# A change to a kernel

A Trainium2 kernel in Tile for eight cores. Each change is traced through the code before it is run; then its result is given, and at the end why.

## The inputs

From the reference program:

~~~python
D_MODEL = 2048
BATCH = 1
SEQ = 256
DEPTH = 2
PLE_DIM = 256
MIX_WIDTH = D_MODEL
DN_WIDTH = MIX_WIDTH // 2
HG_WIDTH = MIX_WIDTH - DN_WIDTH
DN_HEAD_DIM = 128
DN_HEADS = DN_WIDTH // DN_HEAD_DIM
HG_HEAD_DIM = 128
HG_HEADS = HG_WIDTH // HG_HEAD_DIM
CONV_WIDTH = 4
DN_CHUNK = 64
HG_CHUNK = 64
NORM_EPS = 1e-6
L2_EPS = 1e-6
SPLITS = (3 * DN_WIDTH, DN_WIDTH, DN_HEADS, DN_HEADS, HG_WIDTH, HG_WIDTH, HG_WIDTH, HG_WIDTH)
IN_WIDTH = sum(SPLITS)
kernel_name = "hybrid_gdn_hgrn2_parallel_heads"
_drawn_inputs = setup_float32
def setup_float32(seed: int = 0) -> dict:
    key = jax.random.key(0)
    ks = jax.random.split(key, 16)
    f32 = jnp.float32
    x = jax.random.normal(ks[0], (BATCH, SEQ, D_MODEL), f32)
    p = jax.random.normal(ks[1], (DEPTH, BATCH, SEQ, PLE_DIM), f32)
    norm_w = 1.0 + 0.02 * jax.random.normal(ks[2], (DEPTH, D_MODEL), f32)
    w_in = jax.random.normal(ks[3], (DEPTH, D_MODEL, IN_WIDTH), f32) * D_MODEL ** -0.5
    dn_conv_w = jax.random.normal(ks[4], (DEPTH, CONV_WIDTH, 3 * DN_WIDTH), f32) * CONV_WIDTH ** -0.5
    dn_A_log = jnp.log(jax.random.uniform(ks[5], (DEPTH, DN_HEADS), f32, 1.0, 16.0))
    dt = jnp.exp(jax.random.uniform(ks[6], (DEPTH, DN_HEADS), f32, np.log(1e-3), np.log(1e-1)))
    dn_dt_bias = dt + jnp.log(-jnp.expm1(-dt))
    dn_norm_w = 1.0 + 0.02 * jax.random.normal(ks[7], (DEPTH, DN_HEAD_DIM), f32)
    hg_lb_logits = 0.5 * jax.random.normal(ks[8], (DEPTH, HG_WIDTH), f32)
    hg_norm_w = 1.0 + 0.02 * jax.random.normal(ks[9], (DEPTH, HG_HEAD_DIM), f32)
    w_out = jax.random.normal(ks[10], (DEPTH, MIX_WIDTH, D_MODEL), f32) * MIX_WIDTH ** -0.5
    w_ple_up = jax.random.normal(ks[11], (DEPTH, PLE_DIM, D_MODEL), f32) * PLE_DIM ** -0.5
    w_ple_gate = jax.random.normal(ks[12], (DEPTH, D_MODEL, D_MODEL), f32) * D_MODEL ** -0.5
    final_norm_w = 1.0 + 0.02 * jax.random.normal(ks[13], (D_MODEL,), f32)
    return {"x": x, "p": p, "norm_w": norm_w, "w_in": w_in, "dn_conv_w": dn_conv_w,
            "dn_A_log": dn_A_log, "dn_dt_bias": dn_dt_bias, "dn_norm_w": dn_norm_w,
            "hg_lb_logits": hg_lb_logits, "hg_norm_w": hg_norm_w, "w_out": w_out,
            "w_ple_up": w_ple_up, "w_ple_gate": w_ple_gate, "final_norm_w": final_norm_w}
def setup_float32(seed=0):
    import zlib
    import numpy as np
    out = dict(_drawn_inputs(seed))
    spreads = {}
    factors = {'norm_w': 2.826,
     'dn_norm_w': 6.296,
     'hg_lb_logits': 3.452,
     'hg_norm_w': 6.043,
     'final_norm_w': 2.774}
    for name, (base, spread) in spreads.items():
        noise = np.random.default_rng([zlib.crc32(name.encode()), seed]).standard_normal(out[name].shape)
        drawn = base * np.exp(spread * noise) if base else spread * noise
        out[name] = __import__('jax').numpy.asarray(drawn.astype(out[name].dtype))
    for name, factor in factors.items():
        out[name] = (out[name] * factor).astype(out[name].dtype)
    return out
def setup_inputs():
    return {k: jnp.asarray(v).astype(jnp.bfloat16) for k, v in setup_float32(0).items()}
~~~

## The kernel

This version passes the check below. Parts that the changes do not touch are left out, as marked.

~~~python
from concourse import mybir
import concourse.bass as bass
import contextlib
F32 = mybir.dt.float32
BF = mybir.dt.bfloat16
I32 = mybir.dt.int32
ALU = mybir.AluOpType
ACT = mybir.ActivationFunctionType
ALL = ("core_a", "core_b", "hbm")
GROUPS = [list(range(8))]
EPS = 1e-6
SYNC = mybir.DependencyInfo(mybir.DependencyClass.Sync, mybir.DependencyReason.DATA)
def input_shard_spec():
# ... lines 14 to 20 left out
        "final_norm_w": (ALL,),
# ... lines 22 to 27 stand in the diff
class Thread:
    def __init__(self, gen, prio, t):
        self.gen, self.prio, self.t, self.req = gen, prio, t, None
class Sched:
# ... lines 32 to 35 left out
    def add(self, gen, prio=5, t=0.0):
        th = Thread(gen, prio, t)
        self.threads.append(th)
        self.step(th, None)
# ... lines 40 to 58 left out
    def run(self):
        while self.threads:
# ... lines 61 to 99 left out
            e0 = first.req[0]
            s, _, th = min((c for c in cand if c[2].req[0] == e0 and c[0] <= s0 + 0.2), key=lambda c: (c[1], c[0]))
            tok = None
            if len(th.req) > 2 and th.req[2] is not None:
# ... lines 104 to 110 stand in the diff
    ins = {k_: v_[tuple(slice(None) for _ in v_.shape)] for k_, v_ in ins.items()}
# ... lines 112 to 118 stand in the diff
def build(tc, nc, ins, out, es):
    V, S, G, T = nc.vector, nc.scalar, nc.gpsimd, nc.tensor
    cst = es.enter_context(tc.sbuf_pool(name="cst", bufs=1))
    wp = es.enter_context(tc.sbuf_pool(name="wp", bufs=1))
# ... lines 123 to 133 stand in the diff
    xs = sb.tile([128, 2, 2048], BF, name="xs", tag="b8a")
    x_ap = ins["x"][0].rearrange("(t p) d -> p t d", p=128)
    for t in range(2):
        nc.scalar.dma_start(out=xs[:, t, :], in_=x_ap[:, t, :])
# ... lines 138 to 146 left out
    def load_block(l, nm, half=None):
        ks = HALF[half]
        if nm in ("hf", "hi"):
# ... lines 150 to 157 left out
    def load_wide(which, l):
        src = ins["w_out" if which == "wo" else "w_ple_gate"]
# ... lines 160 to 163 left out
    def load_p(l):
        a = nc.sync.dma_start(out=pin[:, l, :, :], in_=ins["p"][l, 0].rearrange("(t p) d -> p t d", p=128))
        wu[l] = wp.tile([128, 2, 256], BF, name=f"wu{l}")
        b = nc.sync.dma_start(out=wu[l][:], in_=ins["w_ple_up"][l].rearrange("(k p) n -> p k n", p=128))
        return [a, b]
    def after(dmas, what):
        for d in dmas:
            tc.add_manual_dep(d.ins, what.ins.name, SYNC, reason="bulk load behind exchange")
# ... lines 172 to 185 left out
    for nm in ("q", "hf", "hi", "hq", "v", "hz", "z"):
        load_block(0, nm)
# ... lines 188 to 193 stand in the diff
        out=wba[1][:], in_=ins["w_in"][1, bass.ds(pid * 256, 256), 4096:4112].rearrange("(c p) n -> p c n", p=128)
    )
    fnw = sb.tile([128, 256], BF, name="fnw")
    ARR0 = {"k": 8.6, "ba": 9.7, "q": 13.5, "fi": 19.3, "hq": 22.2, "v": 25.1, "hz": 28.0, "z": 30.9}
# ... lines 198 to 201 left out
    one_c, eps_c, eps128_c = cc_[:, 0:1], cc_[:, 1:2], cc_[:, 2:3]
    ones_bf = cst.tile([128, 128], BF, name="ones_bf")
# ... lines 204 to 211 stand in the diff
    G.iota(si[:], pattern=[[0, 128]], base=0, channel_multiplier=1)
    idf = cst.tile([128, 128], F32, name="idf")
    V.tensor_tensor(idf[:], ri[:], si[:], op=ALU.is_equal)
    lm = cst.tile([128, 8, 128], BF, name="lm")
    V.tensor_copy(lm[:, 7, :], idf[:])
    idb = lm[:, 7, :]
# ... lines 218 to 226 left out
    for nm in ("k", "q", "v"):
        xpads[nm] = wk.tile([128, 260], BF, name=f"xpad{nm}")
        V.memset(xpads[nm][:, 0:3], 0.0)
    ss0 = sb.tile([128, 2], F32, name="ss0")
    sqj = sb.tile([128, 2048], BF, name="sqj", tag="Am")
# ... lines 232 to 253 stand in the diff
        yield ("at", 2.2)
        tok = yield ("P", 0.1, "i")
        nps = pi.tile([128, 16], BF, name="nps", tag="i")
        T.transpose(nps[:], vec[0:16, :], lm[0:16, 7, 0:16])
# ... lines 258 to 293 stand in the diff
            V.tensor_tensor(
                hT0[:, 4 * q : 4 * q + 4, t * 128 : (t + 1) * 128], tp[:],
                nw0[:, 4 * q : 4 * q + 4].unsqueeze(2).to_broadcast([128, 4, 128]), op=ALU.mult,
# ... lines 297 to 301 left out
    def t_vc():
        yield ("at", 8.8)
        tok = yield ("P", 0.1, "c")
        vps = pc.tile([128, 48], BF, name="vps", tag="c")
        T.transpose(vps[:], vec[:], lm[0:48, 7, 0:48])
        yield ("V", 0.12)
# ... lines 308 to 328 stand in the diff
        yield ("V", 0.14)
        V.tensor_tensor(caus[:], ge[:, 0, :], idb, op=ALU.add)
        yield ("f", ev_lm)
    def t_cm():
# ... lines 333 to 347 stand in the diff
        yield ("f", ev_cm)
    def t_sc():
        m16 = cst.tile([128, 128], I32, name="m16")
# ... lines 351 to 385 left out
        tok = yield ("P", 0.3, "c")
# ... lines 387 to 391 left out
    def t_res():
        yield ("at", 33.0)
        for c in range(2):
            tok = yield ("P", 0.2, "c")
            tp = pc.tile([128, 256], BF, name="tpx", tag="c")
# ... lines 397 to 403 left out
    def layer(l):
        w = W[l]
        E = {}
        def ev(n):
# ... lines 408 to 415 stand in the diff
            evx = X["evx"]
            hk = [evx[:, k % 2, k // 2, :] for k in range(16)]
            rbc = sb.tile([128, 256], F32, name="rbc1")
            rcol = sb.tile([128, 2], F32, name="rcol1")
# ... lines 420 to 428 left out
        A = ctxA.__enter__()
        trig = {}
        def send(cc, slot, dst, src, key, delay=2.9, repeat="R p f -> S p R f"):
            inc = cc.remote_dma_broadcast_einops(dst, src, remote_sem=cc.sems[slot], repeat=repeat)
            trig[key] = cc.last_trigger
            cc.wait_inc(cc.sems[slot], inc, acquire=[dst])
        def t_proj():
            blocks = ["k", "ba", "q", "fi", "hq", "v", "hz", "z"]
            first = []
            for nm in blocks:
                if nm == "ba" and l == 1:
                    continue
                if l == 0:
                    yield ("at", ARR0[nm])
                else:
                    yield ("w", X["arr"][nm])
# ... lines 445 to 455 stand in the diff
                        g, e = kgroups[1]
                        yield ("w", e)
# ... lines 458 to 474 stand in the diff
                            )
# ... lines 476 to 496 stand in the diff
                return t_conv(nm, ps, tok)
# ... lines 498 to 500 left out
        def sigm(src, nm, tok=None, out=None):
            e = wk.tile([128, 256], F32, name=f"e_{nm}")
            yield ("A", 0.3)
# ... lines 504 to 511 stand in the diff
            S.activation(out, e[:], ACT.Exp, scale=-1.0)
# ... lines 513 to 517 left out
        At = wk.tile([128, 384], BF, name="At")
        Pt = wk.tile([128, 384], BF, name="Pt")
        vt = wk.tile([128, 2, 128], BF, name="vt")
        Xf = [None, None]
# ... lines 522 to 529 stand in the diff
            cp = pc.tile([128, 256], F32, name="cp", tag="c")
# ... lines 531 to 534 left out
            sg = wk.tile([128, 256], BF, name=f"s_{nm}")
# ... lines 536 to 569 left out
            xn = kn if nm == "k" else qn
# ... lines 571 to 573 left out
            if nm == "q":
# ... lines 575 to 579 left out
                yield ("w", ev("Dc"))
# ... lines 581 to 590 stand in the diff
                nr = 16
# ... lines 592 to 600 stand in the diff
                yield ("A", 0.31)
                S.activation(rbc[:], rbc[:], ACT.Exp, scale=-0.5)
# ... lines 603 to 618 stand in the diff
                yield ("V", 0.2)
                V.scalar_tensor_tensor(
                    jk2[:], rbc[:, t * 128 : (t + 1) * 128], 1.0, idf[:], op0=ALU.mult, op1=ALU.mult,
# ... lines 622 to 631 stand in the diff
            S.activation(ab[:], bas[:, 1, :], ACT.Abs, bias=dt_c)
            yield ("A", 0.31)
            S.activation(ab[:], ab[:], ACT.Exp, scale=-1.0)
            yield ("A", 0.4)
            S.activation(ab[:], ab[:], ACT.Ln, bias=one_c)
# ... lines 637 to 642 stand in the diff
            yield ("V", 0.6)
            V.tensor_tensor_scan(Sc[:], cc_[:, 0:1].to_broadcast([128, 256]), ab[:], 0.0, op0=ALU.mult, op1=ALU.add)
            scol = wk.tile([128, 2], F32, name="scol")
            for t in range(2):
                jk = wk.tile([128, 128], F32, name="jk")
                yield ("V", 0.2)
                V.scalar_tensor_tensor(
                    jk[:], Sc[:, t * 128 : (t + 1) * 128], 1.0, idf[:], op0=ALU.mult, op1=ALU.mult,
                    accum_out=scol[:, t : t + 1],
                )
            De = wk.tile([128, 384], F32, name="De")
            yield ("V", 0.26)
            V.tensor_scalar(De[:, 0:256], Sc[:], scol[:, 0:1], 0.0, op0=ALU.subtract, op1=ALU.max)
            yield ("V", 0.2)
            V.tensor_scalar(De[:, 256:384], Sc[:, 128:256], scol[:, 1:2], 0.0, op0=ALU.subtract, op1=ALU.max)
            yield ("A", 0.5)
            S.activation(Dc[:], De[:], ACT.Exp, scale=nexpA[:, l : l + 1])
            yield ("w", ev_lm)
            yield ("V", 0.14)
            V.tensor_tensor(Dc[:, 0:128], Dc[:, 0:128], caus[:], op=ALU.mult)
            yield ("V", 0.14)
            V.tensor_tensor(Dc[:, 256:384], Dc[:, 256:384], caus[:], op=ALU.mult)
            yield ("f", ev("Dc"))
        def t_at():
# ... lines 667 to 676 left out
            V.tensor_tensor(At[:], kkp[:], Dc[:], op=ALU.mult)
# ... lines 678 to 689 stand in the diff
            T.matmul(tps[:], BT[:, 0, :], idb, start=True, stop=True)
            XY = w2.tile([128, 2, 128], BF, name=f"XY{t}")
            yield ("V", 0.2)
            V.tensor_tensor(XY[:, 0, :], idb, tps[:], op=ALU.subtract)
            yield ("f", tok)
# ... lines 695 to 700 stand in the diff
                Tm = wk.tile([128, 128], BF, name=f"Tm{t}")
                yield ("A", 0.16)
                S.activation(Tm[:], tps[:], ACT.Copy)
# ... lines 704 to 720 left out
        ef = wk.tile([128, 2, 128], F32, name="ef")
        hv = wk.tile([128, 2, 128], BF, name="hv")
        nrc = wk.tile([128, 2], F32, name="nrc")
        hkk = wk.tile([128, 2, 128], BF, name="hkk")
        hq = wk.tile([128, 2, 128], BF, name="hq")
        EK = sb.tile([128, 2, 2, 8, 128], BF, name="EK", tag="b8a")
        EE, Kx = EK[:, 0], EK[:, 1]
        Qx = sb.tile([128, 2, 8, 128], BF, name="Qx", tag="Qx")
# ... lines 729 to 747 stand in the diff
            yield ("f", ev("nrc"))
        def t_hf():
            yield ("V", 0.2)
            V.tensor_scalar(ef[:], ef[:], 1e18, None, op0=ALU.min)
            l1 = wk.tile([128, 2, 128], F32, name="l1")
# ... lines 753 to 760 left out
            if l == 1:
                yield ("V", 0.34)
                V.tensor_tensor(ef[:], ef[:], lbb[:].unsqueeze(1).to_broadcast([128, 2, 128]), op=ALU.mult)
                l2 = wk.tile([128, 2, 128], F32, name="l2", tag="sgf")
# ... lines 765 to 775 stand in the diff
                    yield ("go", t_ep(t, half), 2)
            tok = yield ("P", 0.13, "c")
            ktp = pc.tile([128, 2, 128], BF, name="ktp", tag="c")
# ... lines 779 to 783 left out
            else:
                S.activation(hkk[:], ktp[:], ACT.Copy, scale=lbp[:, 0:1])
            yield ("f", tok, ev("hkk"))
# ... lines 787 to 796 stand in the diff
            left[f"E{t}"] -= 1
            if left[f"E{t}"] == 0:
                yield ("f", ev(f"E{t}"))
# ... lines 800 to 802 left out
                V.tensor_tensor(
                    Kx[:, t], EE[:, t], hkk[:, t, :].unsqueeze(1).to_broadcast([128, 8, 128]), op=ALU.mult
# ... lines 805 to 819 stand in the diff
            yield ("V", 0.6)
            V.tensor_tensor(
                Qx[:, t], EE[:, t], hq[:, t, :].unsqueeze(1).to_broadcast([128, 8, 128]), op=ALU.mult
# ... lines 823 to 849 left out
        def t_oh():
# ... lines 851 to 856 left out
            for i in range(8):
                T.matmul(oh[:, 128:256], hv[:, 1, :], Am[:, 1, i, :], start=i == 0, stop=False)
            T.matmul(oh[:, 128:256], hv[:, 0, :], Ax[:], start=False, stop=True)
            yield from t_tail(oh, tok, "h", pg, "g")
# ... lines 861 to 876 stand in the diff
            yield ("A", 0.31)
            S.activation(sq[:], o[:], ACT.Square)
# ... lines 879 to 896 left out
            if which == "h":
                send(A, 0, evyb[:], y[:], "yb")
                yield ("fd", ev("yb"), 2.6)
                if l == 0:
                    after([load_block(1, "k", 0), load_block(1, "k", 1)], trig["yb"])
# ... lines 902 to 909 stand in the diff
# ... lines 910 to 935 left out
# ... lines 936 to 943 stand in the diff
                for t in range(2):
                    T.transpose(tp[:, t * 128 : (t + 1) * 128], pin[:, l, t, kk * 128 : (kk + 1) * 128], idb)
# ... lines 946 to 948 left out
            for c in range(2):
                cs = slice(c * 128, (c + 1) * 128)
                tok = yield ("P", 0.25, "c")
                ups_ = pc.tile([128, 256], F32, name="upp", tag="c")
                for kk in range(2):
                    if l == 0:
                        T.matmul(ups_[:], wu[l][:, kk, cs], pT[:, l, kk, :], start=kk == 0, stop=kk == 1)
# ... lines 956 to 976 stand in the diff
                cs = slice(c * 128, (c + 1) * 128)
# ... lines 978 to 984 stand in the diff
            hb = wk.tile([128, 256], BF, name=f"hb{c}")
            if l == 0:
                yield ("w", ev_h0)
# ... lines 988 to 997 left out
            V.tensor_tensor(h1[:, c, :], ps[:], h[:, c, :], op=ALU.add)
            yield ("f", tok, ev(f"hh{c}"))
        B = {}
# ... lines 1001 to 1007 stand in the diff
                B["z"] = [sb.tile([128, 8, 258], BF, name=f"evz{t}") for t in range(2)]
# ... lines 1009 to 1025 stand in the diff
                        T.matmul(ps[:], evh[0][:, R, cs], wg[l][:, 2 * R, :], start=R == 0, stop=False)
            yield ("w", ev("h1"))
            for c in range(2):
                cs = slice(c * 128, (c + 1) * 128)
# ... lines 1030 to 1036 stand in the diff
                        T.matmul(ps[:], evh[1][:, R, cs], wg[l][:, 2 * R + 1, :], start=False, stop=R == 7)
                yield ("go", (t_x if l == 0 else t_fin)(c, ps, tok), 0)
# ... lines 1039 to 1044 left out
            hws = [wk.tile([128, 256], BF, name=f"hw{c}") for c in range(2)]
# ... lines 1046 to 1051 stand in the diff
            S.activation(upw[:, c, :], uph[:, c, :], ACT.Copy, scale=nw_c)
# ... lines 1053 to 1059 stand in the diff
            V.tensor_tensor(m_[:], th[:], upw[:, c, :], op=ALU.mult)
            yield ("V", 0.34)
            V.tensor_tensor(hws[c][:], m_[:], huw[:, c, :], op=ALU.add)
# ... lines 1063 to 1071 left out
        def t_b():
            yield ("w", ev("sq0"), ev("sq1"))
            tok = yield ("P", 0.5, "c")
            bss = pc.tile([16, 512], F32, name="bss", tag="c")
            for c in range(2):
# ... lines 1077 to 1083 stand in the diff
            send(B["cc"], 2, X["evb"][:], bsl[:], "b", repeat="R p f -> S (R p) f")
# ... lines 1085 to 1094 left out
        if l == 1:
            hu = sb.tile([128, 2, 256], F32, name="hut")
            of = sb.tile([128, 2, 8, 256], BF, name="of", tag="b8b")
        def t_hu():
            yield ("w", ev("hh0"), ev("hh1"))
            for t in range(2):
                tok = yield ("P", 0.3, "c")
# ... lines 1102 to 1114 stand in the diff
            V.tensor_tensor(m_[:], th[:], uph[:, t, :], op=ALU.mult)
            yield ("V", 0.34)
            V.tensor_tensor(m_[:], m_[:], hu[:, t, :], op=ALU.add)
# ... lines 1118 to 1143 left out
        def t_fin_a(t, evz, sst):
# ... lines 1145 to 1148 left out
                out=out[0, t * 128 : (t + 1) * 128, :], in_=of[:, t].rearrange("p r n -> p (r n)")
# ... lines 1150 to 1156 stand in the diff
            sch.add(t_vc(), 1)
            sch.add(t_sc(), 4)
            sch.add(t_lm(), 4)
            sch.add(t_cm(), 6)
            sch.add(t_res(), 8)
        t0 = 0.0
# ... lines 1163 to 1171 left out
        for t in range(2):
            for half in range(2):
                sch.add(t_am(t, half), 2, t0)
        sch.add(t_ax(), 2, t0)
# ... lines 1176 to 1181 stand in the diff
                sch.add(t_pre(c), 3, t0)
            sch.add(t_b(), 1, t0)
# ... lines 1184 to 1191 left out
~~~

## The check

Each version is built for the chip and then run in the instruction-level simulator with its race detector on. The run must end, and the outputs must be finite and agree with the reference within bounds. A version can fail by a data race, a semaphore race, a deadlock, NaN or inf, wrong values, a read of memory that it has not written, or a refusal by the build. The simulator fills memory that was never written with NaN and refuses most reads of bytes that still belong to an earlier tile. Tile gives a tile its slot at its first write; tiles of one tag take their slots in the order in which the code first writes them, while other ready work may be reordered; a deadlock over slots is found when the kernel is built. The race detector takes semaphore waits and drains, with what follows from them, as order. Queue order serves between TensorE's matmuls and transposes, except in the row-tile case below; on another engine it does not order a compute instruction's write after an earlier compute instruction's read, whatever the distance. It also counts as data races, when nothing orders them, two engines on one PSUM bank and 32-partition quadrant, reads included; two matmuls from different row tiles of one tiling mode into one bank and quadrant; and two Pool instructions in which different Q7 cores both read or both write the same 16 partitions, the cores being counted from each operand's start partition. A wait on an engine's compute instruction covers its earlier compute instructions. Most reads of SBUF or PSUM bytes last written under another tensor's name are refused, padding included.

## Change 1, to the kernel above

~~~diff
--- before.py
+++ after.py
@@ -22,6 +22,7 @@
     }
 OFF = {"q": 0, "k": 1024, "v": 2048, "z": 3072, "hq": 4112, "hf": 5136, "hi": 6160, "hz": 7184}
 LAT = 0.15
+ET = mybir.EngineType
 class Ev:
     def __init__(self, t=None):
         self.t = t
@@ -104,7 +105,7 @@
                 tok = Ev()
                 self.rings[th.req[2]][1].append(tok)
             self.clk[e0] = s + th.req[1]
-            th.t = s + th.req[1] + LAT
+            th.t = s + th.req[1] + (th.req[3] if len(th.req) > 3 else LAT)
             self.step(th, tok)
 def kernel(tc, ins, outs):
     nc = tc.nc
@@ -112,7 +113,7 @@
     with contextlib.ExitStack() as es:
         es.enter_context(
             tc.manual_schedule(
-                engines={mybir.EngineType.PE, mybir.EngineType.Activation, mybir.EngineType.DVE}
+                engines={ET.PE, ET.Activation, ET.DVE, ET.Pool}
             )
         )
         build(tc, nc, ins, outs[0], es)
@@ -123,11 +124,17 @@
     sb = es.enter_context(tc.sbuf_pool(name="sb", bufs=1))
     wk = es.enter_context(tc.sbuf_pool(name="wk", bufs=1))
     w2 = es.enter_context(tc.sbuf_pool(name="w2", bufs=2))
-    pm = es.enter_context(tc.psum_pool(name="pm", bufs=2))
+    pm = es.enter_context(tc.psum_pool(name="pm", bufs=1))
     pc = es.enter_context(tc.psum_pool(name="pc", bufs=2))
     pi = es.enter_context(tc.psum_pool(name="pi", bufs=2))
     pg = es.enter_context(tc.psum_pool(name="pg", bufs=2))
-    sch = Sched({"mm": 2, "c": 2, "i": 2, "g": 2})
+    sch = Sched({"mm": 4, "c": 2, "i": 2, "g": 2})
+    acc = [pm.tile([128, 2, 256], F32, name=f"acc{b}") for b in range(2)]
+    n_acc = [0]
+    def mm_slot():
+        i = n_acc[0]
+        n_acc[0] += 1
+        return acc[i % 2][:, (i // 2) % 2, :]
     S.preload_act_table_set("natural_log_exp_and_others")
     vec = sb.tile([48, 128], BF, name="vec")
     nc.sync.dma_start(out=vec[0:16, :], in_=ins["norm_w"][0].rearrange("(k p) -> k p", p=128))
@@ -188,6 +195,7 @@
     xo = sb.tile([128, 2, 256], BF, name="xo")
     nc.sync.dma_start(out=xo[:], in_=x_ap[:, :, bass.ds(pid * 256, 256)])
     load_wide("wo", 0)
+    load_p(0)
     load_wide("wg", 0)
     wba[1] = wp.tile([128, 2, 16], BF, name="wba1")
     nc.sync.dma_start(
@@ -204,8 +212,8 @@
     V.memset(ones_bf[:], 1.0)
     ones_f = cst.tile([128, 128], F32, name="ones_f")
     V.memset(ones_f[:], 1.0)
-    o16_f = cst.tile([128, 128], F32, name="o16_f")
-    V.memset(o16_f[:], 1.0 / 16)
+    o16_b = cst.tile([128, 128], BF, name="o16_b")
+    V.memset(o16_b[:], 1.0 / 16)
     ri = cst.tile([128, 128], I32, name="ri")
     G.iota(ri[:], pattern=[[1, 128]], base=0, channel_multiplier=0)
     si = cst.tile([128, 128], I32, name="si")
@@ -232,22 +240,23 @@
     hT0 = sb.tile([128, 16, 256], BF, name="hT0", tag="b8b")
     nw0 = cst.tile([128, 16], F32, name="nw0")
     rcol0 = sb.tile([128, 2], F32, name="rcol0")
-    dg0 = sb.tile([128, 2, 128], F32, name="dg0")
-    rbc0 = sb.tile([128, 256], F32, name="rbc0")
+    ssh = sb.tile([128, 2, 2], F32, name="ssh")
+    xn_ = sb.tile([128, 2, 2048], BF, name="xn_", tag="xn")
+    ev_xn = [Ev(), Ev()]
     ge = sb.tile([128, 8, 128], BF, name="ge", tag="Qx")
     caus = cst.tile([128, 128], BF, name="caus")
     vc = cst.tile([128, 48], F32, name="vc")
     diag = cst.tile([128, 24, 128], BF, name="diag")
     sc = cst.tile([128, 2, 2], F32, name="sc")
     nexpA = cst.tile([128, 2], F32, name="nexpA")
-    sel = cst.tile([128, 2, 128], F32, name="sel")
+    sel = cst.tile([128, 2, 128], BF, name="sel")
     cm = cst.tile([128, 9, 128], BF, name="cm")
     lbp = cst.tile([128, 2], F32, name="lbp")
     lbb = cst.tile([128, 128], F32, name="lbb")
     h_in = sb.tile([128, 2, 256], F32, name="h_0")
     pT = sb.tile([128, 2, 2, 256], BF, name="pT")
     vpid = nc.vector.partition_id()
-    ev_rbc0, ev_diag, ev_lm, ev_cm, ev_sc, ev_h0 = Ev(), [Ev(), Ev()], Ev(), Ev(), Ev(), Ev()
+    ev_diag, ev_lm, ev_cm, ev_sc, ev_h0 = [Ev(), Ev()], Ev(), Ev(), Ev(), Ev()
     ev_hT = [Ev() for _ in range(4)]
     hT_left = [[2] for _ in range(4)]
     def t_nw():
@@ -258,36 +267,43 @@
         yield ("V", 0.1)
         V.tensor_copy(nw0[:], nps[:])
         yield ("f", tok)
-    def t_sq():
-        for t in range(2):
-            yield ("at", 4.05 if t == 0 else 5.7)
-            yield ("A", 1.9)
-            S.activation(sqj[:], xs[:, t, :], ACT.Square, accum_out=ss0[:, t : t + 1])
+    def t_sq(t):
+        t0 = 4.05 if t == 0 else 5.7
+        yield ("go", t_sqv(t, t0), 0)
+        yield ("at", t0)
+        yield ("A", 1.05)
+        S.activation(sqj[:, 0:1024], xs[:, t, 0:1024], ACT.Square, accum_out=ssh[:, t, 0:1])
+        yield ("w", ev_ss[t])
+        yield ("V", 0.07)
+        V.tensor_tensor(ss0[:, t : t + 1], ssh[:, t, 0:1], ssh[:, t, 1:2], op=ALU.add)
         yield ("A", 0.19)
-        S.activation(rcol0[:], ss0[:], ACT.Ln, scale=1.0 / 2048, bias=eps_c)
+        S.activation(rcol0[:, t : t + 1], ss0[:, t : t + 1], ACT.Ln, scale=1.0 / 2048, bias=eps_c)
         yield ("A", 0.1)
-        S.activation(rcol0[:], rcol0[:], ACT.Exp, scale=-0.5)
-        for t in range(2):
-            yield ("V", 0.2)
-            V.tensor_scalar(dg0[:, t, :], idf[:], rcol0[:, t : t + 1], None, op0=ALU.mult)
-        tok = yield ("P", 0.9, "c")
-        rps = pc.tile([128, 256], F32, name="rps", tag="c")
-        T.matmul(rps[:], ones_f[:], dg0[:].rearrange("p t n -> p (t n)"), start=True, stop=True)
-        yield ("V", 0.34)
-        V.tensor_copy(rbc0[:], rps[:])
-        yield ("f", tok, ev_rbc0)
+        S.activation(rcol0[:, t : t + 1], rcol0[:, t : t + 1], ACT.Exp, scale=-0.5)
+        yield ("V", 0.6)
+        V.tensor_scalar(xn_[:, t, :], xs[:, t, :], rcol0[:, t : t + 1], None, op0=ALU.mult)
+        yield ("f", ev_xn[t])
+    ev_ss = [Ev(), Ev()]
+    def t_sqv(t, t0):
+        yield ("at", t0)
+        yield ("V", 1.1)
+        V.scalar_tensor_tensor(
+            sqj[:, 1024:2048], xs[:, t, 1024:2048], 1.0, xs[:, t, 1024:2048], op0=ALU.mult, op1=ALU.mult,
+            accum_out=ssh[:, t, 1:2],
+        )
+        yield ("f", ev_ss[t])
     def t_xpose(t, q):
-        yield ("at", 4.1 if t == 0 else 5.75)
+        yield ("w", ev_xn[t])
         pool, tag = ((pi, "i"), (pg, "g"))[q % 2]
         tok = yield ("P", 0.43, tag)
         tp = pool.tile([128, 4, 128], BF, name="tpx", tag=tag)
         for j in range(4):
-            T.transpose(tp[:, j, :], xs[:, t, (4 * q + j) * 128 : (4 * q + j + 1) * 128], idb)
-        if t == 1 and q == 3:
+            T.transpose(tp[:, j, :], xn_[:, t, (4 * q + j) * 128 : (4 * q + j + 1) * 128], idb)
+        if q % 2 == 1:
             for j in range(4):
-                yield ("A", 0.25)
+                yield ("A", 0.25, None, 0.0)
                 S.activation(
-                    hT0[:, 4 * q + j, 128:256], tp[:, j, :], ACT.Copy, scale=nw0[:, 4 * q + j : 4 * q + j + 1]
+                    hT0[:, 4 * q + j, t * 128 : (t + 1) * 128], tp[:, j, :], ACT.Copy, scale=nw0[:, 4 * q + j : 4 * q + j + 1]
                 )
         else:
             yield ("V", 0.6)
@@ -308,21 +324,25 @@
         V.tensor_copy(vc[:], vps[:])
         yield ("f", tok)
         for i in (1, 4, 7, 10):
-            yield ("V", 0.17)
+            yield ("V", 0.17, None, 0.0)
             V.tensor_scalar(diag[:, i, :], idb, vc[:, 16 + i : 17 + i], None, op0=ALU.mult)
         yield ("f", ev_diag[0])
-        for i in range(12, 24):
-            G.tensor_scalar(diag[:, i, :], idf[:], vc[:, 16 + i : 17 + i], None, op0=ALU.mult)
+        yield ("go", t_diag3(), 12)
         yield ("go", t_diag2(), 4)
         yield ("go", t_lb(), 9)
     def t_diag2():
         for i in (0, 3, 6, 9, 2, 5, 8, 11):
-            yield ("A", 0.29)
+            yield ("A", 0.29, None, 0.0)
             S.activation(diag[:, i, :], idb, ACT.Copy, scale=vc[:, 16 + i : 17 + i])
         yield ("f", ev_diag[1])
+    def t_diag3():
+        yield ("at", 30.0)
+        for i in range(12, 24):
+            yield ("G", 0.6, None, 0.0)
+            G.tensor_scalar(diag[:, i, :], idf[:], vc[:, 16 + i : 17 + i], None, op0=ALU.mult)
     def t_lm():
         for i in range(8):
-            yield ("V", 0.14)
+            yield ("V", 0.14, None, 0.0)
             V.tensor_scalar(ge[:, i, :], xf[:], float(2**i), None, op0=ALU.is_ge)
         yield ("V", 0.53)
         V.tensor_tensor(lm[:, 0:7, :], ge[:, 0:7, :], ge[:, 1:8, :], op=ALU.subtract)
@@ -333,15 +353,15 @@
         bi = cst.tile([128, 128], I32, name="bi")
         ne = cst.tile([128, 128], F32, name="ne")
         for i in range(7):
-            yield ("V", 0.14)
+            yield ("V", 0.14, None, 0.0)
             V.tensor_scalar(bi[:], ri[:], i, 1, op0=ALU.logical_shift_right, op1=ALU.bitwise_and)
-            yield ("V", 0.2)
+            yield ("V", 0.2, None, 0.0)
             V.tensor_tensor(ne[:], up_[:], bi[:], op=ALU.not_equal)
-            yield ("V", 0.2)
+            yield ("V", 0.2, None, 0.0)
             V.scalar_tensor_tensor(
                 cm[:, i if i < 4 else i + 1, :], xr[:], float(2**i), ne[:], op0=ALU.is_lt, op1=ALU.mult
             )
-        yield ("V", 0.14)
+        yield ("V", 0.14, None, 0.0)
         V.tensor_copy(cm[:, 4, :], up_[:])
         yield ("V", 0.14)
         V.tensor_scalar(cm[:, 8, :], up_[:], -1.0, 1.0, op0=ALU.mult, op1=ALU.add)
@@ -408,8 +428,8 @@
             return E.setdefault(n, Ev())
         if l == 0:
             hk = [hT0[:, k, :] for k in range(16)]
-            rbc, rcol = rbc0, rcol0
-            E["rbc"], E["rcol"] = ev_rbc0, ev_rbc0
+            rbc = rcol = None
+            E["rbc"] = E["rcol"] = Ev(0.0)
             h = h_in
             kgroups = [(list(range(4 * q, 4 * q + 4)), ev_hT[q]) for q in range(4)]
         else:
@@ -445,11 +465,11 @@
                 if l == 1 and nm in ("k", "q"):
                     g, e = kgroups[0]
                     yield ("w", e)
-                    tok = yield ("P", 0.25, "mm")
-                    ps = pm.tile([128, 256], F32, name="pp", tag="mm")
+                    tok = yield ("P", 0.25, "mm", 0.0)
+                    ps = mm_slot()
                     for i, k in enumerate(g):
                         if i and i % 2 == 0:
-                            yield ("P", 0.25)
+                            yield ("P", 0.25, None, 0.0)
                         T.matmul(ps[:], w[nm][:, k, :], hk[k], start=i == 0, stop=False)
                     first.append((nm, ps, tok))
                     if nm == "q":
@@ -458,17 +478,17 @@
                         for nm_, ps, tok in first:
                             for i, k in enumerate(g):
                                 if i % 2 == 0:
-                                    yield ("P", 0.25)
+                                    yield ("P", 0.25, None, 0.0 if i < 6 else LAT)
                                 T.matmul(ps[:], w[nm_][:, k, :], hk[k], start=False, stop=i == 7)
                             yield ("go", consume(nm_, ps, tok), PR[nm_])
                     continue
                 if nm == "fi":
                     for t in range(2):
-                        tok = yield ("P", 0.25, "mm")
-                        ps = pm.tile([128, 2, 128], F32, name="pp", tag="mm")
+                        tok = yield ("P", 0.25, "mm", 0.0)
+                        ps = mm_slot().rearrange("p (a b) -> p a b", a=2)
                         for i, k in enumerate(korder):
                             if i and i % 2 == 0:
-                                yield ("P", 0.25)
+                                yield ("P", 0.25, None, 0.0 if i < 14 else LAT)
                             T.matmul(
                                 ps[:], hk[k][:, t * 128 : (t + 1) * 128], w["fi"][:, k, :, :],
                                 start=i == 0, stop=i == 15,
@@ -476,21 +496,22 @@
                         yield ("go", t_fi(t, ps, tok), PR["fi"])
                     continue
                 if nm == "ba":
-                    tok = yield ("P", 0.22, "c")
+                    tok = yield ("P", 0.22, "c", 0.0)
                     ps = pc.tile([16, 256], F32, name="bp", tag="c")
                 else:
                     if l == 0 and nm == "k":
                         yield ("w", ev_hT[0])
-                    tok = yield ("P", 0.22, "mm")
-                    ps = pm.tile([128, 256], F32, name="pp", tag="mm")
+                    tok = yield ("P", 0.22, "mm", 0.0)
+                    ps = mm_slot()
                 for i, k in enumerate(korder):
                     if l == 0 and nm == "k" and i % 4 == 0:
                         yield ("w", ev_hT[i // 4])
                     if i and i % 2 == 0:
-                        yield ("P", 0.22)
+                        yield ("P", 0.22, None, 0.0 if i < 14 else LAT)
                     lhs = wba[0][:, k, :] if nm == "ba" else w[nm][:, k, :]
                     T.matmul(ps[:], lhs, hk[k], start=i == 0, stop=i == 15)
                 yield ("go", t_ba(ps, tok) if nm == "ba" else consume(nm, ps, tok), PR[nm])
+            yield ("f", ev("proj"))
         PR = {"k": 1, "ba": 1, "q": 3, "fi": 2, "hq": 2, "v": 3, "hz": 4, "z": 4}
         def consume(nm, ps, tok):
             if nm in ("k", "q", "v"):
@@ -504,8 +525,12 @@
             S.activation(e[:], src, ACT.Exp, scale=-1.0)
             if tok is not None:
                 yield ("f", tok)
-            yield ("V", 0.2)
-            V.tensor_scalar(e[:], e[:], 1e18, None, op0=ALU.min)
+            if nm in ("q", "v", "hz", "z"):
+                yield ("G", 0.6)
+                G.tensor_scalar(e[:], e[:], 1e18, None, op0=ALU.min)
+            else:
+                yield ("V", 0.2)
+                V.tensor_scalar(e[:], e[:], 1e18, None, op0=ALU.min)
             yield ("A", 0.4)
             S.activation(e[:], e[:], ACT.Ln, bias=one_c)
             yield ("A", 0.31)
@@ -522,8 +547,12 @@
         def t_conv(nm, ps, tok):
             xpad = xpads[nm]
             yield ("w", ev("rbc"))
-            yield ("V", 0.34)
-            V.tensor_tensor(xpad[:, 3:259], ps[:], rbc[:], op=ALU.mult)
+            if l == 0:
+                yield ("A", 0.3)
+                S.activation(xpad[:, 3:259], ps[:], ACT.Copy)
+            else:
+                yield ("V", 0.34)
+                V.tensor_tensor(xpad[:, 3:259], ps[:], rbc[:], op=ALU.mult)
             yield ("f", tok)
             yield ("w", ev_diag[0] if nm == "k" else ev_diag[1])
             tok = yield ("P", 0.5, "c")
@@ -581,10 +610,11 @@
                 yield ("V", 0.47)
                 V.tensor_tensor(Pt[:], qkp[:], Dc[:], op=ALU.mult)
                 yield ("f", tok, ev("Pt"))
-        bas = wk.tile([128, 2, 256], F32, name="bas")
+        bas = wk.tile([128, 2, 256], F32, name="bas") if l == 1 else None
+        batok, barel = [], [2]
         def t_ba(ps, tok):
             if l == 0:
-                src = sb.tile([16, 256], F32, name="ba0")
+                src = sb.tile([16, 256], BF, name="ba0")
                 yield ("V", 0.34)
                 V.tensor_copy(src[:], ps[:])
                 yield ("f", tok)
@@ -592,9 +622,9 @@
             else:
                 src = X["evb"]
                 nr = 128
-                tok = yield ("P", 0.5, "c")
+                tok = yield ("P", 0.14, "c")
                 rps = pc.tile([128, 256], F32, name="rps", tag="c")
-                T.matmul(rps[:], o16_f[:], src[:, 256:512], start=True, stop=True)
+                T.matmul(rps[:], o16_b[:], src[:, 256:512], start=True, stop=True)
                 yield ("A", 0.36)
                 S.activation(rbc[:], rps[:], ACT.Ln, scale=1.0 / 2048, bias=eps_c)
                 yield ("f", tok)
@@ -603,16 +633,21 @@
                 yield ("f", ev("rbc"))
                 yield ("go", t_rcol(), 2)
             yield ("w", ev_sc)
-            tok = yield ("P", 1.0, "c")
+            tok = yield ("P", 0.27, "c")
+            batok.append(tok)
             bap = pc.tile([128, 2, 256], F32, name="bap", tag="c")
             for g in range(2):
                 T.matmul(bap[:, g, :], sel[0:nr, g, :], src[:, 0:256], start=True, stop=True)
+            if l == 0:
+                yield ("go", t_beta(bap), 2)
+                yield from t_decay(bap)
+                return
             yield ("w", ev("rbc"))
             yield ("V", 0.6)
             V.tensor_tensor(bas[:], bap[:], rbc[:].unsqueeze(1).to_broadcast([128, 2, 256]), op=ALU.mult)
             yield ("f", tok)
-            yield ("go", t_beta(), 2)
-            yield from t_decay()
+            yield ("go", t_beta(bas), 2)
+            yield from t_decay(bas)
         def t_rcol():
             for t in range(2):
                 jk2 = wk.tile([128, 128], F32, name="jk2")
@@ -622,10 +657,15 @@
                     accum_out=rcol[:, t : t + 1],
                 )
             yield ("f", ev("rcol"))
-        def t_beta():
+        def ba_done():
+            barel[0] -= 1
+            return barel[0] == 0 and l == 0
+        def t_beta(bas):
             yield from sigm(bas[:, 0, :], "b", None, beta[:])
+            if ba_done():
+                yield ("f", batok[0])
             yield ("f", ev("beta"))
-        def t_decay():
+        def t_decay(bas):
             dt_c = sc[:, 1, l : l + 1]
             ab = wk.tile([128, 256], F32, name="ab")
             yield ("A", 0.4)
@@ -637,6 +677,8 @@
             rl = wk.tile([128, 256], F32, name="rl")
             yield ("V", 0.27)
             V.tensor_scalar(rl[:], bas[:, 1, :], dt_c, 0.0, op0=ALU.add, op1=ALU.max)
+            if ba_done():
+                yield ("f", batok[0])
             yield ("V", 0.34)
             V.tensor_tensor(ab[:], ab[:], rl[:], op=ALU.add)
             Sc = wk.tile([128, 256], F32, name="Sc")
@@ -678,12 +720,20 @@
             yield ("f", tok)
             for t in range(2):
                 yield ("go", t_inv(t), 0)
+        def t_bt(t, BT):
+            yield ("G", 1.3)
+            G.tensor_tensor(
+                BT[:, 3:7, :], At[:, t * 256 : t * 256 + 128].unsqueeze(1).to_broadcast([128, 4, 128]),
+                lm[:, 3:7, :], op=ALU.mult,
+            )
+            yield ("f", ev(f"BT{t}"))
         def t_inv(t):
             BT = wk.tile([128, 7, 128], BF, name=f"BT{t}")
-            yield ("V", 0.54)
+            yield ("go", t_bt(t, BT), 0)
+            yield ("V", 0.3)
             V.tensor_tensor(
-                BT[:], At[:, t * 256 : t * 256 + 128].unsqueeze(1).to_broadcast([128, 7, 128]),
-                lm[:, 0:7, :], op=ALU.mult,
+                BT[:, 0:3, :], At[:, t * 256 : t * 256 + 128].unsqueeze(1).to_broadcast([128, 3, 128]),
+                lm[:, 0:3, :], op=ALU.mult,
             )
             tok = yield ("P", 0.07, "i")
             tps = pi.tile([128, 128], F32, name="tps", tag="i")
@@ -695,6 +745,8 @@
             yield ("V", 0.14)
             V.tensor_tensor(XY[:, 1, :], idb, BT[:, 0, :], op=ALU.subtract)
             for i in range(1, 7):
+                if i == 3:
+                    yield ("w", ev(f"BT{t}"))
                 tok = yield ("P", 0.07, "i")
                 tps = pi.tile([128, 128], F32, name="tps", tag="i")
                 T.matmul(tps[:], BT[:, i, :], XY[:, 0, :], start=True, stop=True)
@@ -729,19 +781,21 @@
         Am = sb.tile([128, 2, 8, 128], BF, name="Am", tag="Am")
         Ax = wk.tile([128, 128], BF, name="Ax")
         nh = wk.tile([128, 2, 128], BF, name="nh")
-        nl = wk.tile([128, 2, 128], BF, name="nl")
         left = {"fi": 2, "E0": 2, "E1": 2, "am": 5}
         def t_fi(t, ps, tok):
             yield ("w", ev("nrc"))
+            yield ("A", 0.25, None, 0.0)
+            S.activation(ef[:, t, :], ps[:, 0, :], ACT.Exp, scale=nrc[:, t : t + 1] if l else -1.0)
             yield ("A", 0.25)
-            S.activation(ef[:, t, :], ps[:, 0, :], ACT.Exp, scale=nrc[:, t : t + 1])
-            yield ("A", 0.25)
-            S.activation(hv[:, t, :], ps[:, 1, :], ACT.Copy, scale=rcol[:, t : t + 1])
+            S.activation(hv[:, t, :], ps[:, 1, :], ACT.Copy, scale=rcol[:, t : t + 1] if l else 1.0)
             yield ("f", tok)
             left["fi"] -= 1
             if left["fi"] == 0:
                 yield from t_hf()
         def t_nrc():
+            if l == 0:
+                yield ("f", ev("nrc"))
+                return
             yield ("w", ev("rcol"))
             yield ("V", 0.07)
             V.tensor_scalar(nrc[:], rcol[:], -1.0, None, op0=ALU.mult)
@@ -765,11 +819,10 @@
                 yield ("A", 0.4)
                 S.activation(l2[:], ef[:], ACT.Ln, bias=one_c)
                 yield ("V", 0.34)
-                V.tensor_tensor(l1[:], l1[:], l2[:], op=ALU.subtract)
-            yield ("V", 0.2)
-            V.tensor_copy(nh[:], l1[:])
-            yield ("V", 0.34)
-            V.tensor_tensor(nl[:], l1[:], nh[:], op=ALU.subtract)
+                V.tensor_tensor(nh[:], l1[:], l2[:], op=ALU.subtract)
+            else:
+                yield ("V", 0.2)
+                V.tensor_copy(nh[:], l1[:])
             yield ("f", ev("nl"))
             for t in range(2):
                 for half in range(2):
@@ -787,10 +840,9 @@
         def t_ep(t, half):
             yield ("w", ev_cm)
             c0 = 4 * half + (1 if half and t else 0)
-            tok = yield ("P", 0.53, "g")
+            tok = yield ("P", 0.27, "g")
             ep = pg.tile([128, 4, 128], F32, name="ep", tag="g")
-            T.matmul(ep[:], nh[:, t, :], cm[:, c0 : c0 + 4, :], start=True, stop=False)
-            T.matmul(ep[:], nl[:, t, :], cm[:, c0 : c0 + 4, :], start=False, stop=True)
+            T.matmul(ep[:], nh[:, t, :], cm[:, c0 : c0 + 4, :], start=True, stop=True)
             yield ("A", 0.48)
             S.activation(EE[:, t, half * 4 : half * 4 + 4, :], ep[:], ACT.Exp, scale=-1.0)
             yield ("f", tok)
@@ -805,15 +857,19 @@
                 )
                 yield ("f", ev(f"K{t}"))
         def t_hq(ps, tok):
-            hqs = wk.tile([128, 256], F32, name="hqs")
-            yield ("w", ev("rbc"))
-            yield ("V", 0.34)
-            V.tensor_tensor(hqs[:], ps[:], rbc[:], op=ALU.mult)
-            yield ("f", tok)
+            hqs = ps
+            if l == 1:
+                hqs = wk.tile([128, 256], F32, name="hqs")
+                yield ("w", ev("rbc"))
+                yield ("V", 0.34)
+                V.tensor_tensor(hqs[:], ps[:], rbc[:], op=ALU.mult)
+                yield ("f", tok)
             sg = wk.tile([128, 256], BF, name="s_hq")
             yield from sigm(hqs[:], "hq", None, sg[:])
             yield ("V", 0.34)
             V.tensor_tensor(hq[:].rearrange("p t n -> p (t n)"), hqs[:], sg[:], op=ALU.mult)
+            if l == 0:
+                yield ("f", tok)
             yield ("f", ev("hq"))
         def t_qx(t):
             yield ("w", ev("hq"))
@@ -861,16 +917,21 @@
         zg = {}
         def t_z(nm, ps, tok):
             zs = wk.tile([128, 256], F32, name=f"zs{nm}")
-            yield ("w", ev("rbc"))
-            yield ("V", 0.34)
-            V.tensor_tensor(zs[:], ps[:], rbc[:], op=ALU.mult)
-            yield ("f", tok)
+            zi = ps
+            if l == 1:
+                zi = zs
+                yield ("w", ev("rbc"))
+                yield ("V", 0.34)
+                V.tensor_tensor(zs[:], ps[:], rbc[:], op=ALU.mult)
+                yield ("f", tok)
             sg = wk.tile([128, 256], BF, name=f"s_{nm}")
-            yield from sigm(zs[:], nm, None, sg[:])
+            yield from sigm(zi[:], nm, None, sg[:])
             wcol = (44 if nm == "hz" else 42) + l
             yield ("V", 0.34)
-            V.scalar_tensor_tensor(zs[:], zs[:], vc[:, wcol : wcol + 1], sg[:], op0=ALU.mult, op1=ALU.mult)
+            V.scalar_tensor_tensor(zs[:], zi[:], vc[:, wcol : wcol + 1], sg[:], op0=ALU.mult, op1=ALU.mult)
             zg[nm] = zs
+            if l == 0:
+                yield ("f", tok)
             yield ("f", ev("z" + nm))
         def t_tail(o, tok, which, pool, tag):
             sq = wk.tile([128, 256], BF, name=f"osq{which}")
@@ -902,8 +963,6 @@
             else:
                 send(A, 1, evya[:], y[:], "ya")
                 yield ("fd", ev("ya"), 2.6)
-                if l == 0:
-                    after(load_p(0), trig["ya"])
         def t_u():
             yield ("w", ev("X0"), ev("vt"))
             U = wk.tile([128, 2, 128], BF, name="U")
@@ -936,8 +995,9 @@
             yield from t_tail(od, tok, "d", pi, "i")
         uph = wk.tile([128, 2, 256], F32, name="uph")
         def t_up():
-            yield ("w", ev("ya"))
-            yield ("at", 0)
+            yield ("at", 36.0 if l == 0 else 0.0)
+            if l == 1:
+                yield ("w", ev("X0"))
             for kk in range(2):
                 tok = yield ("P", 0.2, "c")
                 tp = pc.tile([128, 256], BF, name="tpx", tag="c")
@@ -956,21 +1016,21 @@
                     else:
                         T.matmul(ups_[:], pT[:, l, kk, cs], wu[l][:, kk, :], start=kk == 0, stop=kk == 1)
                 yield ("A", 0.3)
-                S.activation(uph[:, c, :], ups_[:], ACT.Copy)
+                S.activation(uph[:, c, :], ups_[:], ACT.Copy, scale=0.5)
                 yield ("f", tok)
             yield ("f", ev("up"))
         h1 = sb.tile([128, 2, 256], F32, name=f"h1_{l}", tag="h1")
         def t_out():
             held = []
-            yield ("w", ev("yb"))
+            yield ("w", ev("yb"), ev("proj"))
             for c in range(2):
                 cs = slice(c * 128, (c + 1) * 128)
-                tok = yield ("P", 0.25, "mm")
-                ps = pm.tile([128, 256], F32, name="pp", tag="mm")
+                tok = yield ("P", 0.25, "mm", 0.0)
+                ps = mm_slot()
                 held.append((ps, tok))
                 for R in range(8):
                     if R and R % 2 == 0:
-                        yield ("P", 0.25)
+                        yield ("P", 0.25, None, 0.0 if R < 6 else LAT)
                     T.matmul(ps[:], wo[l][:, 8 + R, cs], evyb[:, R, :], start=R == 0, stop=False)
             yield ("w", ev("ya"))
             for c in range(2):
@@ -978,7 +1038,7 @@
                 ps, tok = held[c]
                 for R in range(8):
                     if R % 2 == 0:
-                        yield ("P", 0.25)
+                        yield ("P", 0.25, None, 0.0 if R < 6 else LAT)
                     T.matmul(ps[:], wo[l][:, R, cs], evya[:, R, :], start=False, stop=R == 7)
                 yield ("go", t_h(c, ps, tok), 0)
         def t_h(c, ps, tok):
@@ -1001,7 +1061,7 @@
         def open_b():
             if l == 0:
                 evx = sb.tile([128, 2, 8, 256], BF, name="evx", tag="b8b")
-                evb = sb.tile([128, 512], F32, name="evb")
+                evb = sb.tile([128, 512], BF, name="evb")
                 X["evx"], X["evb"] = evx, evb
                 shared = [evx[:], evb[:]]
             else:
@@ -1009,17 +1069,25 @@
                 shared = [B["z"][0][:], B["z"][1][:]]
             B["ctx"] = tc.collective(replica_groups=GROUPS, shared_outs=shared, sems=3 if l == 0 else 2)
             B["cc"] = B["ctx"].__enter__()
+        def t_tab():
+            yield ("w", ev("ya"))
+            yield ("A", 1.3)
+            S.preload_act_table_set("exp_and_others")
+        def t_tab2():
+            yield ("w", ev("th0"), ev("th1"))
+            yield ("A", 1.3)
+            S.preload_act_table_set("natural_log_exp_and_others")
         def t_gate():
             held = []
             yield ("w", ev("h0"))
             for c in range(2):
                 cs = slice(c * 128, (c + 1) * 128)
-                tok = yield ("P", 0.25, "mm")
-                ps = pm.tile([128, 256], F32, name="pp", tag="mm")
+                tok = yield ("P", 0.25, "mm", 0.0)
+                ps = mm_slot()
                 held.append((ps, tok))
                 for R in range(8):
                     if R and R % 2 == 0:
-                        yield ("P", 0.25)
+                        yield ("P", 0.25, None, 0.0 if R < 6 else LAT)
                     if l == 0:
                         T.matmul(ps[:], wg[l][:, 2 * R, cs], evh[0][:, R, :], start=R == 0, stop=False)
                     else:
@@ -1030,7 +1098,7 @@
                 ps, tok = held[c]
                 for R in range(8):
                     if R % 2 == 0:
-                        yield ("P", 0.25)
+                        yield ("P", 0.25, None, 0.0 if R < 6 else LAT)
                     if l == 0:
                         T.matmul(ps[:], wg[l][:, 2 * R + 1, cs], evh[1][:, R, :], start=False, stop=R == 7)
                     else:
@@ -1046,6 +1114,8 @@
         def t_pre(c):
             nw_c = vc[:, 40 + c : 41 + c]
             yield ("w", ev(f"hh{c}"), ev("up"))
+            yield ("V", 0.34)
+            V.tensor_tensor(h1[:, c, :], h1[:, c, :], uph[:, c, :], op=ALU.add)
             yield ("A", 0.36)
             S.activation(huw[:, c, :], h1[:, c, :], ACT.Copy, scale=nw_c)
             yield ("A", 0.36)
@@ -1053,7 +1123,9 @@
             yield ("f", ev(f"pre{c}"))
         def t_x(c, ps, tok):
             th = wk.tile([128, 256], F32, name=f"th{c}")
-            yield from sigm(ps[:], f"g{c}", tok, th[:])
+            yield ("A", 0.3)
+            S.activation(th[:], ps[:], ACT.Tanh, scale=0.5)
+            yield ("f", tok, ev(f"th{c}"))
             yield ("w", ev(f"pre{c}"))
             m_ = wk.tile([128, 256], F32, name=f"m{c}")
             yield ("V", 0.34)
@@ -1077,7 +1149,7 @@
                 T.matmul(bss[:, 0:256], wba[1][:, c, :], hws[c][:], start=c == 0, stop=c == 1)
             for c in range(2):
                 T.matmul(bss[:, 256:512], ones_bf[:, 0:16], sqn[:, c, :], start=c == 0, stop=c == 1)
-            bsl = sb.tile([16, 512], F32, name="bsl")
+            bsl = sb.tile([16, 512], BF, name="bsl")
             yield ("V", 0.6)
             V.tensor_copy(bsl[:], bss[:])
             yield ("f", tok)
@@ -1102,13 +1174,16 @@
                 tp = pc.tile([128, 256], F32, name="tpf", tag="c")
                 for c in range(2):
                     T.transpose(tp[:, c * 128 : (c + 1) * 128], h1[:, c, t * 128 : (t + 1) * 128], idf[:])
-                yield ("A", 0.3)
-                S.activation(hu[:, t, :], tp[:], ACT.Copy)
+                yield ("w", ev("up"))
+                yield ("V", 0.34)
+                V.tensor_tensor(hu[:, t, :], tp[:], uph[:, t, :], op=ALU.add)
                 yield ("f", tok)
             yield ("f", ev("hu"))
         def t_fin(t, ps, tok):
             th = wk.tile([128, 256], F32, name=f"th{t}")
-            yield from sigm(ps[:], f"g{t}", tok, th[:])
+            yield ("A", 0.3)
+            S.activation(th[:], ps[:], ACT.Tanh, scale=0.5)
+            yield ("f", tok, ev(f"th{t}"))
             yield ("w", ev("hu"), ev("up"))
             m_ = wk.tile([128, 256], F32, name=f"m{t}")
             yield ("V", 0.34)
@@ -1150,7 +1225,8 @@
             )
         if l == 0:
             sch.add(t_nw(), 0)
-            sch.add(t_sq(), 0)
+            for t in range(2):
+                sch.add(t_sq(t), 0)
             for t in range(2):
                 for q in range(4):
                     sch.add(t_xpose(t, q), 1)
@@ -1176,6 +1252,8 @@
         sch.add(t_oh(), 1, t0)
         sch.add(t_up(), 7, t0)
         sch.add(t_out(), 4, t0)
+        sch.add(t_tab(), 0, t0)
+        sch.add(t_tab2(), 0, t0)
         sch.add(t_gate(), 4, t0)
         if l == 0:
             for c in range(2):
~~~

### Trace

1. The diff, in order.
- `ET`, the fourth request field, and `ET.Pool` in `manual_schedule`: model latency and Pool program order.
- `pm` goes to `bufs=1` with `acc0`, `acc1` of `[128, 2, 256]` F32; `mm_slot` hands out halves; ring "mm" becomes 4.
- `load_p(0)` is issued early; `o16_b`, `sel`, `ba0`, `evb`, `bsl` become BF.
- Layer 0 normalises x into `xn_` (tag "xn") before the transposes; `rbc0` and `dg0` go; `ssh` appears.
- `t_diag3`, the clamp in `sigm` and `t_bt` put work on Pool.
- Layer 0 reads `bap`, `hqs` and `zi` straight from PSUM; `nl` is dropped.
- `t_up` is retimed and scaled by 0.5; the gates use Tanh; `t_tab` and `t_tab2` preload tables; t_out also waits for `proj`.

2. PSUM space. One `acc` tile is 2*256*4 = 2048 bytes, one bank. Two from `pm`, two each from `pc`, `pi` and `pg` make 8, which is what exists.

3. Can two open groups share a bank? `acc[i % 2][:, (i // 2) % 2, :]` puts slots i and i+2 in one bank. The Trainium skill's PSUM page says a start clears the written bits of the whole bank, so an open neighbour would lose its partial sum.
Layer 0: k=0, q=1, fi=2 and 3, hq=4, v=5, hz=6, z=7. One generator writes them, each finishing its 16 k steps before the next starts.
t_out takes 8 and 9 (banks 0 and 1), both open together but in different banks. It waits `ev("yb"), ev("proj")`, so z is closed.
t_gate takes 10 and 11, again banks 0 and 1, after `ev("h0")`. Slot 9 is closed by then if t_out's last eight matmuls, about 1 µs, are emitted before the exchange started from t_h(0) arrives, which the `send` default models as 2.9 µs.
Layer 1 k=12 (bank 0) and q=13 (bank 1) are open together in different banks, behind another exchange. No open pair shares a bank.

4. A closed slot only has its bits cleared, and the data stays. The unchanged `bap` loop already does two starts in one bank and reads both halves.

5. Does PE filling slot i+2 collide with ACT or DVE reading slot i? Both are one tile, `acc0` or `acc1`. Same-bank accesses by two engines within one tensor are serialised by the dependency tracker, disjoint halves included. The order used is program order, so no cycle arises. The same tracking covers ACT's `Abs` and DVE's `rl` on `bap`.

6. Slot tokens. `ba_done()` counts 2 to 0, so `batok[0]` is freed once, after both readers; neither t_beta nor t_decay asks for a "c" slot. In layer 0, t_hq and t_z free their token after their last PSUM read. With four "mm" tokens, those threads need nothing from later projections.

7. t_hu now waits `ev("up")` while holding a "c" slot, and t_up needs four "c" slots. Could they lock? t_hu first waits `hh0` and `hh1`, which lie after ya, t_out and t_h. Layer 1 t_up starts at `X0`, well before, and PE is idle during the ya exchange (2.6 modelled), so even priority 7 gets about 1.4 µs of PE. t_up finishes first.

8. New first reads. `ssh[:, t, 0:1]` is written by ACT and `ssh[:, t, 1:2]` by DVE; `ev_ss[t]` is waited before the add. `rcol0` is handled by column. `xn_[:, t, :]` is written before `ev_xn[t]`, which each t_xpose awaits. `nw0` comes from t_nw at 2.2. The accumulator output overwrites, as `scol` without a memset already relies on.
`sqj` is split into disjoint halves, and its two rounds are tracked accesses of one tile.

9. Layer 0 without rbc: `hT0` is already normalised, so q, k, v, fi, ba, hq and z need no scale. `E["rbc"] = E["rcol"] = Ev(0.0)` satisfies waits. `t_nrc` fires its event and returns; t_fi uses -1.0 and 1.0 for l=0, so the unwritten `nrc` is not read.

10. t_diag3 begins at 30.0 and takes 12*0.6 = 7.2. Planes 12 to 23 are presumably layer 1's. That layer reads `X["evx"]`, made by layer 0's open_b, and its convs follow several exchanges. The writes therefore come first in program order, and tile dependencies do the rest.

11. Pool operands: `e` is SBUF F32; `BT[:, 3:7, :]`, `At` and `lm` are SBUF BF. No PSUM is touched and every operand starts at partition 0, so each Q7 core keeps its own partitions. BT planes 0:3 come from DVE and 3:7 from Pool, with `ev(f"BT{t}")` waited at i == 3. Whether the scheduler's clocks know "G" is in lines left out.

12. Dtypes: `sel` with `ba0` or `evb`, and `o16_b` with `evb`, are BF pairs. 1/16 is exact, and 8 ranks with 16 duplicated rows still sum to the total. How t_sc fills or otherwise uses `sel` is left out.

13. Each new PSUM reader on DVE, `hqs` with `sg`, `zi` with `sg`, `rl` on `bap` and, in t_hu, `tp` with `uph`, has one PSUM tensor input, which the PSUM page allows.

14. Gate algebra: u*sigmoid(g) = (u/2)*tanh(g/2) + u/2. `uph` carries u/2, `h1` or `hu` gains u/2, and Tanh has scale 0.5. Does the in-place `h1` spoil `hb`? The add to `h1` ends t_h, with `hh` fired after it, and t_pre waits `hh`. The `hb` lines come before that write, so they cannot depend on it.

15. Tables: the ScalarE page lists tanh in `exp_and_others`. Ln work follows t_tab2, which waits for both `th` events; an activation outside the active set gets its own load, so a stray one costs time.

16. Precision: `nh` alone carries a relative error of about 2^-9 in each log-decay. With values near 0.7, 64 terms give a random error near 0.01 in an exponent, mostly where the factor has decayed. bf16 partials of ba and of the squares cost about 0.4 percent each. These are comparable with other bf16 steps.

17. `load_p(0)` uses `pin` and `wu`; where they are made is left out. t_up, at 36.0, reads tracked DMA destinations. SBUF gains 8 KiB for `xn_` and loses roughly 4 to 5 KiB; the total cannot be formed.

18. No printed line leads to a fault. The riskiest access is PE writing one half of `acc` while ACT or DVE reads the other. It is closed by the two halves being one tile, with a single generator closing each projection group. Small remaining risks are precision and unseen lines. The forecast is a pass.

Verdict before the run: it passes the check (chance of passing: 77 in 100).

### Result

The version passed the check.

## Why change 1 passed

A near version read memory that it had not written, or went out of bounds:

~~~text
concourse.bass_interp.WorkerFailure: Worker process crashed during simulation: 2 (exit code 1), 3 (exit code 1), 4 (exit code 1), 5 (exit code 1), 7 (exit code 1), 8 (exit code 1)
Worker 2 raised RuntimeError: Attempt to read data for sbuf tensor hT0_205 (id: 41) accessed memory that's partially uninitialized
(The other workers' errors are in this exception's `raised`, and on stderr.)
~~~

From that version to this one:

~~~diff
--- before.py
+++ after.py
@@ -304,5 +304,5 @@
                 yield ("A", 0.25, None, 0.0)
                 S.activation(
-                    hT0[:, 4 * q + j, 128:256], tp[:, j, :], ACT.Copy, scale=nw0[:, 4 * q + j : 4 * q + j + 1]
+                    hT0[:, 4 * q + j, t * 128 : (t + 1) * 128], tp[:, j, :], ACT.Copy, scale=nw0[:, 4 * q + j : 4 * q + j + 1]
                 )
         else:
~~~

The place that could most easily have broken is the widened ACT branch in `t_xpose`. The old condition `if t == 1 and q == 3:` admitted only `t == 1`, so a fixed `128:256` was correct there. The new condition `if q % 2 == 1:` also sends `t = 0`, with `q = 1` and `q = 3`, to ACT. The destination must then follow `t`, and it does: `hT0[:, 4 * q + j, t * 128 : (t + 1) * 128]`.

The near version differs only in that slice. With `128:256` kept, `t = 0` and `t = 1` both write the upper half. Columns 0 to 127 of `hT0` planes 4 to 7 and 12 to 15 then get no write, while the even `q` go through DVE with the `t` slice.

The projections read all 256 columns through `hk = [hT0[:, k, :] for k in range(16)]`. The simulator's message names `hT0_205` as "partially uninitialized", which fits. The reading instruction is not named; it is likely a layer 0 projection matmul on planes 4 to 7.

The deciding rule comes from the check's terms and the message: most reads of memory that was never written are refused, and this read of `hT0` was. The event `ev_hT` gives order, but cannot show that both halves were written.

On a chip. No chip run of this version is shown, and a pass in the simulator leaves that open.

The trace in hindsight. No step traced the deciding slice: step 8 lists new first reads without `hT0`, and step 9 says "`hT0` is already normalised" without checking which columns are written. The pass was forecast with its closest risk unexamined. Three steps are false. Step 3, "which the `send` default models as 2.9 µs": the printed body of `send` never uses `delay`, and the printed `fd` requests, those for `yb` and `ya`, are 2.6. Step 7, "about 1.4 µs of PE": the printed requests of `t_up` are 0.2 + 0.2 + 0.25 + 0.25 = 0.9. Step 17, "loses roughly 4 to 5 KiB": `dg0`, `rbc0`, `o16`, `sel`, `nl`, `ba0`, `evb` and `bsl` give 5888 bytes, and `e_g0` with `e_g1` another 2048, so 7936. Steps 10, 11, 12, 14 and 17 leaned on left-out lines, and step 16 on a guessed 64 terms. The pass settles, as far as this check goes, the space, precision and Pool scheduling doubts.

To carry over. When a branch condition is widened to more loop values, check every constant index in its body that was right only for the old values, and check that the writes over all trips cover what the later reader takes.
